# Rework of the layer-norm group order and statistics placement, the mixer work interleaving, and the start-up weight loads and input casts

A Trainium2 kernel in raw Bass for eight cores, reviewed for correctness before it was run.

## The reference

~~~python
import jax, jax.numpy as jnp
from jax import lax
import numpy as np
D_MODEL = 2048
BATCH = 4
SEQ = 2048
DEPTH = 4
DEC_BATCH = 128
DEC_SEQ = 8
PAST_LEN = 16384
PAGE_SIZE = 128
POOL_WIDTH = D_MODEL // 4
POOL_WINDOWS = (2, 4, 8, 16)
POOL_GROUPS = len(POOL_WINDOWS)
POOL_GROUP_DIM = POOL_WIDTH // POOL_GROUPS
POOL_HIST = max(POOL_WINDOWS) - 1
GMLP_WIDTH = D_MODEL // 2
GMLP_HEADS = 8
GMLP_HEAD_DIM = GMLP_WIDTH // GMLP_HEADS
CHUNK = 128
CONV_WIDTH = D_MODEL // 4
CONV_K = 3
CONV_HIST = CONV_K - 1
MIX_WIDTH = POOL_WIDTH + GMLP_WIDTH + CONV_WIDTH
IN_WIDTH = POOL_WIDTH + 2 * GMLP_WIDTH + 3 * CONV_WIDTH
IN_SPLITS = (POOL_WIDTH, POOL_WIDTH + GMLP_WIDTH, POOL_WIDTH + 2 * GMLP_WIDTH,
             POOL_WIDTH + 2 * GMLP_WIDTH + CONV_WIDTH, POOL_WIDTH + 2 * GMLP_WIDTH + 2 * CONV_WIDTH)
D_FF = 4 * D_MODEL
ALPHA = (2 * DEPTH) ** 0.25
BETA = (8 * DEPTH) ** -0.25
LN_EPS = 1e-5
kernel_name = 'hybrid_pool_gmlp_conv_decoder_step'
def _layernorm(x, g, b):
    xf = x.astype(jnp.float32)
    mu = jnp.mean(xf, axis=-1, keepdims=True)
    var = jnp.mean(jnp.square(xf - mu), axis=-1, keepdims=True)
    y = (xf - mu) * lax.rsqrt(var + LN_EPS) * g.astype(jnp.float32) + b.astype(jnp.float32)
    return y.astype(x.dtype)
def _pool_mixer(p, p_hist, pos0, w_pool, pool_scale):
    L = p.shape[1]
    ext = jnp.concatenate([p_hist, p], axis=1)
    ext32 = ext.astype(jnp.float32)
    csum = jnp.concatenate([jnp.zeros_like(ext32[:, :1]), jnp.cumsum(ext32, axis=1)], axis=1)
    end = csum[:, POOL_HIST + 1:POOL_HIST + 1 + L]
    pos = pos0 + jnp.arange(L)
    means = []
    for g, w in enumerate(POOL_WINDOWS):
        cs = slice(g * POOL_GROUP_DIM, (g + 1) * POOL_GROUP_DIM)
        start = csum[:, POOL_HIST + 1 - w:POOL_HIST + 1 - w + L, cs]
        count = jnp.minimum(w, pos + 1).astype(jnp.float32)[None, :, None]
        means.append((end[..., cs] - start) / count)
    pooled = jnp.concatenate(means, axis=-1).astype(p.dtype)
    d = (pooled - p).reshape(p.shape[0], L, POOL_GROUPS, POOL_GROUP_DIM)
    out = jnp.einsum('blgc,gce->blge', d, w_pool).reshape(p.shape[0], L, POOL_WIDTH)
    return out * pool_scale, ext[:, -POOL_HIST:]
def _spatial_gate(u, v, w_s, b_s):
    B_, L, _ = v.shape
    Lp = -(-L // CHUNK) * CHUNK
    vp = v if Lp == L else jnp.pad(v, ((0, 0), (0, Lp - L), (0, 0)))
    v5 = vp.reshape(B_, Lp // CHUNK, CHUNK, GMLP_HEADS, GMLP_HEAD_DIM)
    mask = jnp.tril(jnp.ones((CHUNK, CHUNK), w_s.dtype))
    mixed = jnp.einsum('hij,bcjhd->bcihd', w_s * mask, v5) + jnp.transpose(b_s)[:, :, None]
    mixed = mixed.reshape(B_, Lp, GMLP_WIDTH)[:, :L]
    return u * mixed
def _short_conv(z, z_hist, w_conv):
    L = z.shape[1]
    ext = jnp.concatenate([z_hist, z], axis=1)
    y = w_conv[0] * ext[:, 0:L]
    for k in range(1, CONV_K):
        y = y + w_conv[k] * ext[:, k:k + L]
    return y, ext[:, -CONV_HIST:]
def _layer(x, pool_hist, conv_hist, pos0, w_in, w_pool, pool_scale, ln_v_g, ln_v_b, w_s, b_s,
           w_conv, w_out, ln1_g, ln1_b, w_ff1, w_ff2, ln2_g, ln2_b):
    proj = jnp.einsum('bld,de->ble', x, w_in)
    p, u, v, gate_b, gate_c, z = jnp.split(proj, IN_SPLITS, axis=-1)
    a_out, pool_new = _pool_mixer(p, pool_hist, pos0, w_pool, pool_scale)
    u = jax.nn.gelu(u)
    v = _layernorm(jax.nn.gelu(v), ln_v_g, ln_v_b)
    b_out = _spatial_gate(u, v, w_s, b_s)
    conv_y, conv_new = _short_conv(gate_c * z, conv_hist, w_conv)
    c_out = gate_b * conv_y
    mix = jnp.concatenate([a_out, b_out, c_out], axis=-1)
    h = _layernorm(ALPHA * x + jnp.einsum('ble,ed->bld', mix, w_out), ln1_g, ln1_b)
    f = jnp.einsum('blf,fd->bld', jnp.square(jax.nn.relu(jnp.einsum('bld,df->blf', h, w_ff1))), w_ff2)
    x = _layernorm(ALPHA * h + f, ln2_g, ln2_b)
    return x, pool_new, conv_new, v
def setup_inputs(seed: int = 0) -> dict:
    key = jax.random.key(seed)
    ks = jax.random.split(key, 20)
    nrm = jax.random.normal
    return {
        'x_prompt': nrm(ks[0], (BATCH, SEQ, D_MODEL), jnp.float32),
        'x_sample': nrm(ks[1], (DEC_BATCH, DEC_SEQ, D_MODEL), jnp.float32),
        'state_pool': nrm(ks[2], (DEPTH, DEC_BATCH, POOL_HIST, POOL_WIDTH), jnp.float32),
        'state_conv': nrm(ks[3], (DEPTH, DEC_BATCH, CONV_HIST, CONV_WIDTH), jnp.float32),
        'w_in': nrm(ks[4], (DEPTH, D_MODEL, IN_WIDTH), jnp.float32) * D_MODEL ** -0.5,
        'w_pool': nrm(ks[5], (DEPTH, POOL_GROUPS, POOL_GROUP_DIM, POOL_GROUP_DIM), jnp.float32) * POOL_GROUP_DIM ** -0.5,
        'pool_scale': 1.0 + 0.1 * nrm(ks[6], (DEPTH, POOL_WIDTH), jnp.float32),
        'ln_v_g': 1.0 + 0.05 * nrm(ks[7], (DEPTH, GMLP_WIDTH), jnp.float32),
        'ln_v_b': 0.02 * nrm(ks[8], (DEPTH, GMLP_WIDTH), jnp.float32),
        'w_s': nrm(ks[9], (DEPTH, GMLP_HEADS, CHUNK, CHUNK), jnp.float32) * CHUNK ** -0.5,
        'b_s': 1.0 + 0.1 * nrm(ks[10], (DEPTH, GMLP_HEADS, CHUNK), jnp.float32),
        'w_conv': nrm(ks[11], (DEPTH, CONV_K, CONV_WIDTH), jnp.float32) * CONV_K ** -0.5,
        'w_out': nrm(ks[12], (DEPTH, MIX_WIDTH, D_MODEL), jnp.float32) * (MIX_WIDTH ** -0.5 * BETA),
        'ln1_g': 1.0 + 0.05 * nrm(ks[13], (DEPTH, D_MODEL), jnp.float32),
        'ln1_b': 0.02 * nrm(ks[14], (DEPTH, D_MODEL), jnp.float32),
        'w_ff1': nrm(ks[15], (DEPTH, D_MODEL, D_FF), jnp.float32) * D_MODEL ** -0.5,
        'w_ff2': nrm(ks[16], (DEPTH, D_FF, D_MODEL), jnp.float32) * (D_FF ** -0.5 * BETA),
        'ln2_g': 1.0 + 0.05 * nrm(ks[17], (DEPTH, D_MODEL), jnp.float32),
        'ln2_b': 0.02 * nrm(ks[18], (DEPTH, D_MODEL), jnp.float32),
    }
def reference(x_prompt, x_sample, state_pool, state_conv, w_in, w_pool, pool_scale, ln_v_g, ln_v_b,
              w_s, b_s, w_conv, w_out, ln1_g, ln1_b, w_ff1, w_ff2, ln2_g, ln2_b):
    xp, xs = x_prompt, x_sample
    nb = xp.shape[0]
    pool_p, conv_p, pool_s, conv_s, chunk_v_s = [], [], [], [], []
    for l in range(DEPTH):
        wl = (w_in[l], w_pool[l], pool_scale[l], ln_v_g[l], ln_v_b[l], w_s[l], b_s[l], w_conv[l],
              w_out[l], ln1_g[l], ln1_b[l], w_ff1[l], w_ff2[l], ln2_g[l], ln2_b[l])
        hist_pool0 = jnp.zeros((nb, POOL_HIST, POOL_WIDTH), xp.dtype)
        hist_conv0 = jnp.zeros((nb, CONV_HIST, CONV_WIDTH), xp.dtype)
        xp, pn, cn, _ = _layer(xp, hist_pool0, hist_conv0, 0, *wl)
        pool_p.append(pn)
        conv_p.append(cn)
        xs, pn, cn, vs = _layer(xs, state_pool[l], state_conv[l], PAST_LEN, *wl)
        pool_s.append(pn)
        conv_s.append(cn)
        chunk_v_s.append(vs)
    return (xp, xs, jnp.stack(pool_p), jnp.stack(conv_p), jnp.stack(pool_s), jnp.stack(conv_s), jnp.stack(chunk_v_s))
~~~

## The kernel before

This version passed the check below.

Parts that the change does not touch are left out, as marked.

~~~python
import bisect
from contextlib import ExitStack
import numpy as np
import concourse.bass as bass
import concourse.mybir as mybir
from concourse.bass_utils import run_bass_kernel_spmd
F32 = mybir.dt.float32
BF16 = mybir.dt.bfloat16
AF = mybir.ActivationFunctionType
ALU = mybir.AluOpType
DEPTH = 4
D = 2048
ALPHA = (2 * DEPTH) ** 0.25
EPS = 1e-5
WINDOWS = (2, 4, 8, 16)
TIN = 1296
XO = 16
TX = TIN - XO
C_T, C_E, C_OWN, C_S = 16, 128, 144, 1168
P_START = (0, 112, 128, 128)
O_START = (16, 128, 128, 128)
GB = ((0, 400), (400, 784), (784, 1296))
ORDER = (2, 1, 0)
NWB = 176
NSLOT = 10
NV = 96
def group_of(c):
    for g, (a, b) in enumerate(GB):
        if a <= c < b:
            return g
def groups(start):
    return {g: (max(a, start), b) for g, (a, b) in enumerate(GB)}
class Eng:
    def __init__(self, h, sem, name):
        self.h, self.sem, self.name = h, sem, name
        self.instrs = []
        self.inc_idx = []
        self.inc_val = {}
        self.n_inc = 0
        self.waited = {}
        self.eager = False
    def ensure_inc(self, idx):
        k = bisect.bisect_left(self.inc_idx, idx)
        if k < len(self.inc_idx):
            return self.inc_val[self.inc_idx[k]]
        self.n_inc += 1
# ... lines 47 to 61 left out
class DSem:
    def __init__(self, sem, name):
        self.sem, self.name, self.count = sem, name, 0
class Rot:
    def __init__(self, items):
        self.items, self.i = items, 0
    def next(self):
        it = self.items[self.i % len(self.items)]
        self.i += 1
        return it
class Cells:
    def __init__(self):
        self.w = {}
        self.r = {}
        self.base = {}
        self.memo = {}
    def place(self, name, byte, size):
        self.base[name] = (byte, size)
    def of(self, x):
        if isinstance(x, tuple):
# ... lines 82 to 84 left out
        got = self.memo.get(key)
        if got is None:
            byte, size = self.base[x.tensor.name]
            row = dims[0][0]
            starts = [x.offset % row]
# ... lines 90 to 132 left out
def build(depth=DEPTH):
    nc = bass.Bass("TRN2", target_bir_lowering=False)
    def din(name, shape):
        return nc.dram_tensor(name, list(shape), F32, kind="ExternalInput").ap()
    def dout(name, shape):
        return nc.dram_tensor(name, list(shape), F32, kind="ExternalOutput").ap()
# ... lines 139 to 165 left out
    xs_d = nc.dram_tensor("xspill", [128, 16, TX], F32, kind="Internal").ap()
    with ExitStack() as es:
        def sem(name):
            return es.enter_context(nc.semaphore(name))
        PE = Eng(nc.tensor, sem("s_pe"), "pe")
        ACT = Eng(nc.scalar, sem("s_act"), "act")
        DVE = Eng(nc.vector, sem("s_dve"), "dve")
        POOL = Eng(nc.gpsimd, sem("s_pool"), "pool")
        SP = Eng(nc.sync, sem("s_sp"), "sp")
        ACT.eager = True
        DVE.eager = True
        cells = Cells()
        def dsem(name):
            return DSem(sem(name), name)
        lo_sb = (nc.sbuf_base + 63) // 64 * 64
        arena = es.enter_context(nc.sbuf_tensor("arena", [128, (nc.sbuf_usable_end - lo_sb) // 64 * 16], F32))
        top = {'at': lo_sb}
        def at(name, shape, dt, byte):
            t = nc.alloc_sbuf_tensor_at(name, [128] + list(shape), dt, offset=byte)
            cells.place(t.name, byte, 4 if dt == F32 else 2)
            return t
        def sb(name, shape, dt=F32):
# ... lines 188 to 193 left out
        X = sb("X", [16, TX])
        x_byte = cells.base[X.name][0]
        actg = {g: sb(f"act{g}", [16, GB[g][1] - GB[g][0]], BF16) for g in (2, 1, 0)}
        mixT = sb("mixT", [16, TX], BF16)
        mix_byte = cells.base[mixT.name][0]
        wsl = sb("wsl", [NSLOT, 16, 128], BF16)
        rn0 = [sb("rnA", [512]), sb("rnB", [512])]
        onesf = sb("onesf", [128])
        onesb = sb("onesb", [128], BF16)
        rn_byte = cells.base[rn0[0].name][0]
        tril = at("tril_t", [128], F32, rn_byte)
        blk = at("blk_t", [128], F32, rn_byte + 512)
# ... lines 206 to 224 left out
        vg = at("vg", [1024], F32, x_byte + 22528 + 16384)
        vbeta = at("vbeta", [1024], F32, x_byte + 22528 + 20480)
        gcb = [at(f"gcb{i}", [TIN], F32, x_byte + 22528 + i * 5248) for i in range(2)]
        czb = [at(f"czb{i}", [TIN], F32, x_byte + 22528 + 10496 + i * 5248) for i in range(2)]
        vtm = at("vtm", [10, 1024], BF16, x_byte + 47104)
        WT = at("WT", [8, 128], BF16, x_byte + 67584)
        CB = at("CB", [8, 128], F32, x_byte + 69632)
        CBs = at("CBs", [8, 128], F32, x_byte + 73728)
        wpool = at("wpool_t", [4, 128], BF16, x_byte + 77824)
        CBE = at("CBE", [8, 16], F32, x_byte + 78848)
        WE = at("WE", [8, 16], BF16, x_byte + 79360)
        eb = at("eb", [32], F32, x_byte + 79616)
        WTs = at("WTs", [8, 128], BF16, x_byte + 79872)
        ce = at("ce", [18], F32, x_byte + 22400)
        ey = at("ey", [16], F32, x_byte + 5184)
        ssum = [at(f"ssum{i}", [C_S], F32, mix_byte + 8 * TX + i * 4736) for i in range(2)]
        xst = {2: at("xst2", [16, 512], F32, mix_byte), 1: at("xst1", [16, 384], F32, x_byte),
               0: at("xst0", [16, 400], F32, x_byte + 24576)}
        a0 = cells.base[actg[0].name][0]
        a1 = cells.base[actg[1].name][0]
        sacc, qacc, o = {}, {}, 0
        for g in (2, 1, 0):
            n = (GB[g][1] - GB[g][0]) * 4
            sacc[g] = at(f"sacc{g}", [n // 4], F32, a0 + o)
            qacc[g] = at(f"qacc{g}", [n // 4], F32, a0 + o + n)
            o += 2 * n
        sq12 = Rot([at(f"sqt{i}", [512], F32, a1 + i * 2048) for i in range(2)])
        sq0 = Rot([at("sqt2", [400], F32, a0 + o)])
        sqt = {2: sq12, 1: sq12, 0: sq0}
        rn = {2: rn0, 0: rn0, 1: [at("rnC", [512], F32, a0), at("rnD", [512], F32, a0 + 2048)]}
        banks = Rot([(es.enter_context(nc.psum_tensor(f"pb_{i}", [128, 512], F32)), ('ps', i)) for i in range(8)])
        def op(eng, fn, reads=(), writes=(), acc=False, force=False):
            for d in cells.deps(reads, () if acc else writes):
                eng.wait_for(d)
            eng.instrs.append(fn())
            idx = len(eng.instrs) - 1
            if eng.eager or force:
                eng.ensure_inc(idx)
            cells.mark(('e', eng, idx), reads, writes)
        def dma(q, out, in_, ds, reads=(), writes=()):
            for d in cells.deps(reads, writes):
                q.wait_for(d)
            q.h.dma_start(out=out, in_=in_).then_inc(ds.sem, 16)
            ds.count += 16
            cells.mark(('d', ds, ds.count), reads, writes)
        def act(out, in_, func, reads, writes, bias=None, scale=None):
            kw = {}
            if bias is not None:
                kw['bias'] = bias
            if scale is not None:
                kw['scale'] = scale
            op(ACT, lambda: nc.scalar.activation(out=out, in_=in_, func=func, **kw), reads, writes)
        def tt(out, in0, in1, o_, reads, writes):
            op(DVE, lambda: nc.vector.tensor_tensor(out=out, in0=in0, in1=in1, op=o_), reads, writes)
        def ts(out, in0, s1, s2, o0, o1, reads, writes):
            kw = {'scalar1': s1, 'scalar2': s2, 'op0': o0}
            if s2 is not None:
                kw['op1'] = o1
            op(DVE, lambda: nc.vector.tensor_scalar(out=out, in0=in0, **kw), reads, writes)
        def stt(out, in0, scalar, in1, o0, o1, reads, writes):
            op(DVE, lambda: nc.vector.scalar_tensor_tensor(out=out, in0=in0, scalar=scalar, in1=in1, op0=o0, op1=o1),
               reads, writes)
        def vcopy(out, in_, reads, writes):
            op(DVE, lambda: nc.vector.tensor_copy(out=out, in_=in_), reads, writes)
        def mm(out, lhsT, rhs, start, stop, reads, bank, first):
            op(PE, lambda: nc.tensor.matmul(out, lhsT, rhs, start=start, stop=stop), reads, [bank], acc=not first,
               force=bool(stop))
        wds = [dsem(f"wds{i}") for i in range(NSLOT)]
        nblk = depth * NWB
        wst = {'issue': 0, 'use': 0}
        def w_issue():
            b = wst['issue']
            if b >= nblk:
                return
            s = b % NSLOT
            dma(POOL, wsl[:, s].rearrange("p a b -> p (a b)"), wb_d[b], wds[s], writes=[wsl[:, s]])
            wst['issue'] += 1
        def w_get():
            b = wst['use']
            wst['use'] += 1
            return b % NSLOT
        def actc(dc, c0, c1):
            g = group_of(c0)
            return actg[g][:, dc, c0 - GB[g][0]:c1 - GB[g][0]]
        def mixc(k, c0, c1):
            return mixT[:, k, c0 - XO:c1 - XO]
        def xc(k, c0, c1):
            return X[:, k, c0 - XO:c1 - XO]
        def fm(s, c0, c1, src, ks):
            pt, bk = banks.next()
            for i, k in enumerate(ks):
                lw, rh = wsl[:, s, k, :], src(k, c0, c1)
                mm(pt[:, 0:c1 - c0], lw, rh, i == 0, i == 15, [lw, rh], bk, i == 0)
            return pt, bk
        def fm4(places, c0, c1):
            got = [banks.next() for _ in range(4)]
            for k in range(16):
                for i, (pt, bk) in enumerate(got):
                    lw, rh = wsl[:, places[i], k, :], actc(k, c0, c1)
                    mm(pt[:, 0:c1 - c0], lw, rh, k == 0, k == 15, [lw, rh], bk, k == 0)
            return got
        K16 = list(range(16))
        KW = [0, 1, 2, 3, 4, 5, 8, 9, 10, 11, 12, 13, 14, 15, 6, 7]
        xin_ds = [[dsem(f"xin{g}_{q}") for q in range(4)] for g in range(3)]
        for g in ORDER:
            if g < 2:
                SP.wait_for(('d', xin_ds[g + 1][3], 16))
            for q in range(4):
                d = xst[g][:, 4 * q:4 * q + 4, :]
                dma(SP, d, xg_d[g][:, 4 * q:4 * q + 4, :], xin_ds[g][q], writes=[d])
        cst = dsem("cst")
        for dst, src in ((vecs[:, 0], vec_d[:, 0:NV]), (rc0[:], rc0_d), (flag[:, 0:2], flag_d), (onesf[:], ones_d)):
            dma(SP, dst, src, cst, writes=[dst])
        for dst in (vecs[:, 0], rc0[:], flag[:, 0:2], onesf[:]):
            for c in cells.of(dst):
                cells.w[c] = ('d', cst, cst.count)
        def vec(l, i):
            return vecs[:, l % 2, i:i + 1]
# ... lines 343 to 352 left out
        def q_flush():
            while pend:
                q, s_ = pend.pop()
                tt(q, q, s_, ALU.add, [q, s_], [q])
        def stat_acc(e, g, c0, c1, off):
            n = c1 - c0
            x, s_, q = xc(e, c0, c1), sacc[g][:, 0:n], qacc[g][:, 0:n]
            ro = [] if off is None else [off]
            if e == 0:
                if off is None:
                    vcopy(s_, x, [x], [s_])
                else:
                    ts(s_, x, off, None, ALU.add, None, [x] + ro, [s_])
                act(q, x, AF.Square, [x] + ro, [q], bias=off)
                return
            if off is None:
                tt(s_, x, s_, ALU.add, [x, s_], [s_])
            else:
                stt(s_, x, off, s_, ALU.add, ALU.add, [x, s_] + ro, [s_])
            q_flush()
            sq = sqt[g].next()[:, 0:n]
            act(sq, x, AF.Square, [x] + ro, [sq], bias=off)
            pend.append((q, sq))
        def ln_stats(g, c0, c1):
            n = c1 - c0
            s_, q = sacc[g][:, 0:n], qacc[g][:, 0:n]
            pm, bm = banks.next()
            mm(pm[:, 0:n], onesf[:], s_, True, True, [onesf[:], s_], bm, True)
            pq, bq = banks.next()
            mm(pq[:, 0:n], onesf[:], q, True, True, [onesf[:], q], bq, True)
            a, b = rn[g][0][:, 0:n], rn[g][1][:, 0:n]
            m2 = sqt[g].next()[:, 0:n]
            act(m2, pm[:, 0:n], AF.Square, [bm], [m2])
            act(a, pm[:, 0:n], AF.Copy, [bm], [a])
            tt(b, pq[:, 0:n], m2, ALU.subtract, [bq, m2], [b])
            ts(b, b, 0.0, None, ALU.max, None, [b], [b])
            act(b, b, AF.Ln, [b, epst[:, 0:1]], [b], bias=epst[:, 0:1], scale=1.0)
            act(b, b, AF.Exp, [b], [b], scale=-0.5)
            stt(a, a, -1.0, b, ALU.mult, ALU.mult, [a, b], [a])
        def ln_items(l, g, c0, c1, off, gi, bi, after=None):
            n = c1 - c0
            a, b = rn[g][0][:, 0:n], rn[g][1][:, 0:n]
            def piece(c):
                x = xc(c, c0, c1)
                def scale():
                    if off is None:
                        tt(x, x, b, ALU.mult, [x, b], [x])
                    else:
                        o_ = off(c)
                        stt(x, x, o_, b, ALU.add, ALU.mult, [x, b, o_], [x])
                def shift():
                    tt(x, x, a, ALU.add, [x, a], [x])
                    gg, bb = vec(l, gi + c), vec(l, bi + c)
                    if after == 'y':
                        act(x, x, AF.Identity, [x, gg, bb], [x], scale=gg, bias=bb)
                    else:
                        h = actc(c, c0, c1)
                        act(h, x, AF.Identity, [x, gg, bb], [h], scale=gg, bias=bb)
                    if after is not None and c % 4 == 3:
                        after_dma(l, g, c // 4, c0, c1, after)
                return scale, shift
            return [piece(c) for c in range(16)]
        def after_dma(l, g, q, c0, c1, what):
            src = X[:, 4 * q:4 * q + 4, c0 - XO:c1 - XO]
            if what == 'y':
                dma(SP, y_d[:, 4 * q:4 * q + 4, c0 - C_E:c1 - C_E], src, y_ds[g], reads=[src])
            else:
                s0 = max(c0, O_START[l + 1])
                src = X[:, 4 * q:4 * q + 4, s0 - XO:c1 - XO]
                dma(SP, xs_d[:, 4 * q:4 * q + 4, s0 - XO:c1 - XO], src, spill_ds[q][g], reads=[src],
                    writes=[('xs', c, g) for c in range(4 * q, 4 * q + 4)])
        todo = []
        def drain(k):
            while k > 0 and todo:
                n = min(k, 2, len(todo))
                now = [todo.pop(0) for _ in range(n)]
                for scale, _ in now:
                    scale()
                for _, shift in now:
                    shift()
                k -= n
        def tail(og, src, ks, resid, accum, items, rate=(1, 1, 2), order=ORDER):
            places = [w_get() for _ in range(8)]
            prev = None
            for gi, g in enumerate(order):
                c0, c1 = og[g]
                for i in range(8):
                    pt, bk = fm(places[i], c0, c1, src, ks)
                    if gi == 2:
                        w_issue()
                    now = [todo.pop(0) for _ in range(min(rate[gi], len(todo)))]
                    for scale, _ in now:
                        scale()
                    resid(8 + i, g, c0, c1, pt, bk)
                    for _, shift in now:
                        shift()
                    accum(8 + i, g, c0, c1)
                    if prev is not None and i == 2:
                        p0, p1 = og[prev]
                        ln_stats(prev, p0, p1)
                        todo.extend(items(prev, p0, p1))
                q_flush()
                prev = g
            return prev
        def head(og, sink, last, items):
            places = [w_get() for _ in range(8)]
            for gi, g in enumerate(ORDER):
                c0, c1 = og[g]
                if last is not None:
                    drain(len(todo) - (16 if gi < 2 else 0))
                if gi < 2:
                    for i, (pt, bk) in enumerate(fm4(places, c0, c1)):
                        sink(i, c0, c1, pt, bk)
                if last is not None:
                    drain(6)
                for i in range(4 if gi < 2 else 0, 8):
                    if last is not None:
                        if gi == 0 and i == 6:
                            p0, p1 = items[1][last]
                            ln_stats(last, p0, p1)
                            todo.extend(items[0](last, p0, p1))
                        drain(3)
                    pt, bk = fm(places[i], c0, c1, actc, K16)
                    if gi == 2:
                        w_issue()
                    sink(i, c0, c1, pt, bk)
        def load_layer(l):
            dma(SP, histt[:].rearrange("p a b c -> p a (b c)"), hist_d[l], dd["hist_i"], writes=[histt[:]])
            f = "p a b -> p (a b)"
            for d, src, n in ((tril, tril_d, "tril_i"), (blk, blk_d, "blk_i")):
                dma(SP, d[:], src, dd[n], writes=[d[:]])
            dma(SP, maskE[:].rearrange(f), maskE_d, dd["me_i"], writes=[maskE[:]])
            dma(SP, CB[:].rearrange(f), wsT_d[l], dd["wst_i"], writes=[CB[:]])
            dma(SP, CBs[:].rearrange(f), wsTp_d[l], dd["wsp_i"], writes=[CBs[:]])
            dma(SP, CBE[:].rearrange(f), wsE_d[l], dd["wse_i"], writes=[CBE[:]])
            dma(SP, vg[:], lnv_g[l:l + 1, :].partition_broadcast(128), dd["vg_i"], writes=[vg[:]])
            dma(SP, vbeta[:], lnv_b[l:l + 1, :].partition_broadcast(128), dd["vb_i"], writes=[vbeta[:]])
            dma(SP, czs[:].rearrange("p a b c -> p (a b c)"), sconv_d[l], dd["sconv_i"], writes=[czs[:]])
            if l + 1 < depth:
                d = vecs[:, (l + 1) % 2]
                dma(SP, d, vec_d[:, (l + 1) * NV:(l + 2) * NV], dd["vec_i"], writes=[d])
            dma(POOL, wpool[:].rearrange(f), wpool_d[l], dd["wpool_i"], writes=[wpool[:]])
        def mix_weights(l):
            tt(WT[:], CB[:], tril[:].unsqueeze(1).broadcast_to([128, 8, 128]), ALU.mult, [CB[:], tril[:]], [WT[:]])
# ... lines 497 to 499 left out
            f = "p a b -> p (a b)"
            dma(SP, CBE[:].rearrange(f), bsE_d[l:l + 1, :].partition_broadcast(128), dd["bse_i"], writes=[CBE[:]])
            dma(SP, CB[:].rearrange(f), bs_d[l:l + 1, :].partition_broadcast(128), dd["bs_i"], writes=[CB[:]])
            dma(SP, CBs[:].rearrange(f), bss_d[l:l + 1, :].partition_broadcast(128), dd["bss_i"], writes=[CBs[:]])
        def mix_bias(l):
            for wt, cb in ((WT, CB), (WTs, CBs)):
                for half in range(2):
                    pt, bk = banks.next()
                    rh = wt[:, half * 4:half * 4 + 4, :]
                    mm(pt[:, :], onesb[:], rh, True, True, [onesb[:], rh], bk, True)
                    for j in range(4):
                        h = half * 4 + j
                        c, b = cb[:, h, :], vec(l, V_LVB + h)
                        stt(c, pt[:, j * 128:(j + 1) * 128], b, c, ALU.mult, ALU.add, [bk, c, b], [c])
            pt, bk = banks.next()
            mm(pt[:, 0:128], onesb[:], WE[:], True, True, [onesb[:], WE[:]], bk, True)
            for h in range(8):
                c, b = CBE[:, h, :], vec(l, V_LVB + h)
                stt(c, pt[:, h * 16:(h + 1) * 16], b, c, ALU.mult, ALU.add, [bk, c, b], [c])
        def u_sink(i, c0, c1, pt, bk):
            o_ = mixc(8 + i, c0, c1)
            act(o_, pt[:, 0:c1 - c0], AF.Gelu_apprx_tanh, [bk], [o_])
        def before_e(l, dst, src, n):
            own = src[:, C_S - n:C_S]
            if l < 2:
                i0, f0, f1 = src[:, C_E - n:C_E], flag[:, 0:1], flag[:, 1:2]
                ts(dst, i0, f0, None, ALU.mult, None, [i0, f0], [dst])
                stt(dst, own, f1, dst, ALU.mult, ALU.add, [own, f1, dst], [dst])
            else:
                vcopy(dst, own, [own], [dst])
        def pool_proj(l, gi, s):
            p0, o0 = P_START[l], O_START[l]
            buf = pb[gi % 2]
            pg = groups(p0)
            for g in ORDER:
                c0, c1 = pg[g]
                pt, bk = fm(s, c0, c1, actc, K16)
                d = buf[:, c0:c1]
                act(d, pt[:, 0:c1 - c0], AF.Copy, [bk], [d])
            w = WINDOWS[gi]
            before_e(l, eb[:, 0:15], buf, 15)
            d, e = eb[:, 15:31], buf[:, C_E:C_OWN]
# ... lines 542 to 544 left out
            d = buf[:, C_S - 15:C_S]
            e = ptail[:, gi * 16:gi * 16 + 15]
            vcopy(e, d, [d], [e])
            ps_ = histt[:, gi]
# ... lines 549 to 576 left out
            stt(o_.rearrange("p (s t) -> p s t", t=8), i0, 1.0 / w, i1, ALU.mult, ALU.subtract, [i0, i1], [o_])
        def pool_map(l, gi):
            og = groups(O_START[l])
            for g in ORDER:
# ... lines 581 to 586 left out
        def v_stage(l):
# ... lines 588 to 593 left out
            for ci, ch in enumerate(chunks):
# ... lines 595 to 627 left out
                for i, (kind, vi, c) in enumerate(ch):
# ... lines 629 to 631 left out
                    if kind == 'S':
# ... lines 633 to 635 left out
                        dma(SP, chunkv_d[l], x, dd["chv_o"], reads=[x])
        def b_head(l, h):
            og = groups(O_START[l])
            for g in ORDER:
# ... lines 640 to 655 left out
                for vi, wt, cb, n, c, e in segs:
                    lw = vtm[0:n, vi, h * 128:(h + 1) * 128]
                    mm(pt[:, c - c0:e - c0], lw, wt, True, True, [lw, wt], bk, c == c0)
                gs = vec(l, V_LVG + h)
                runs = []
                for vi, wt, cb, n, c, e in segs:
# ... lines 662 to 665 left out
                for b, c, e, own in runs:
                    d = pt[:, c - c0:e - c0]
                    nt = (e - c) // 128
                    if own and nt > 1:
                        d3 = d.rearrange("p (t i) -> p t i", i=128)
                        b3 = b.unsqueeze(1).broadcast_to([128, nt, 128])
                        stt(d3, d3, gs, b3, ALU.mult, ALU.add, [bk, b, gs], [bk])
                    else:
                        stt(d, d, gs, b, ALU.mult, ALU.add, [bk, b, gs], [bk])
                u = mixc(8 + h, c0, c1)
                tt(u, pt[:, 0:c1 - c0], u, ALU.mult, [bk, u], [u])
        def c_gate(l, e, s):
            for g in ORDER:
                c0, c1 = groups(P_START[l])[g]
                pt, bk = fm(s, c0, c1, actc, K16)
                d = gcb[e % 2][:, c0:c1]
                act(d, pt[:, 0:c1 - c0], AF.Copy, [bk], [d])
        def c_z(l, e, s):
            p0, o0 = P_START[l], O_START[l]
            cz, y = czb[e % 2], gcb[e % 2]
            for g in ORDER:
                c0, c1 = groups(p0)[g]
                pt, bk = fm(s, c0, c1, actc, K16)
                d, i1 = cz[:, c0:c1], y[:, c0:c1]
                tt(d, pt[:, 0:c1 - c0], i1, ALU.mult, [bk, i1], [d])
# ... lines 691 to 718 left out
            stt(o_.rearrange("p (s t) -> p s t", t=8), i0, w[2], ysm[:], ALU.mult, ALU.add, [i0, w[2], ysm[:]], [o_])
        def c_out(l, e, s):
            og = groups(O_START[l])
            for g in ORDER:
                c0, c1 = og[g]
                pt, bk = fm(s, c0, c1, actc, K16)
                d, i1 = mixc(4 + e, c0, c1), gcb[e % 2][:, c0:c1]
                tt(d, pt[:, 0:c1 - c0], i1, ALU.mult, [bk, i1], [d])
        def reload(l, q):
            o0 = O_START[l]
            d = X[:, 2 * q:2 * q + 2, o0 - XO:]
            if l == 0:
                dma(SP, d, xres_d[:, 2 * q:2 * q + 2, :], rel_ds[q], writes=[d])
            else:
                dma(SP, d, xs_d[:, 2 * q:2 * q + 2, o0 - XO:], rel_ds[q],
                    reads=[('xs', c, g) for c in (2 * q, 2 * q + 1) for g in range(3)], writes=[d])
        op(DVE, lambda: nc.vector.memset(epst[:], EPS), [], [epst[:]])
        op(DVE, lambda: nc.vector.memset(ptail[:], 0.0), [], [ptail[:]])
        for _ in range(8):
            w_issue()
        POOL.wait_for(('d', xin_ds[0][3], 16))
        for _ in range(NSLOT - 8):
            w_issue()
        for g in ORDER:
            for k in range(0, 16, 2):
                s, d = xst[g][:, k:k + 2, :], actg[g][:, k:k + 2, :]
                if k % 4:
                    act(d, s, AF.Copy, [s], [d])
                else:
                    vcopy(d, s, [s], [d])
        ts(onesb[:], onesf[:], 2048.0, None, ALU.mult, None, [onesf[:]], [onesb[:]])
        def alphas(l):
            for k, gi in enumerate((V_LN1G, V_LN2G)):
                o_, i0 = agab[:, l % 2, 32 * k:32 * k + 32], vecs[:, l % 2, gi:gi + 32]
                ts(o_, i0, ALPHA, None, ALU.mult, None, [i0], [o_])
        alphas(0)
        def layer(l, last, ln2):
            o0 = O_START[l]
            og = groups(o0)
            final = l == depth - 1
            head(og, u_sink, last, ln2)
            load_layer(l)
            pool_proj(l, 0, w_get())
            w_issue()
            v_stage(l)
            for gi in range(1, 4):
                pool_proj(l, gi, w_get())
                w_issue()
                if gi == 1:
                    mix_bias(l)
            dma(SP, ptail_d[l], ptail[:], dd["pt_o"], reads=[ptail[:]])
            dma(SP, pools_d[l], histt[:].rearrange("p a b c -> p a (b c)"), dd["pl_o"], reads=[histt[:]])
            work = [lambda h=h: b_head(l, h) for h in range(8)]
            work[3:3] = [lambda g=g: pool_map(l, g) for g in range(4)]
            work.pop(0)()
            for half in range(2):
                for e in (2 * half, 2 * half + 1):
                    for block in (c_gate, c_z):
                        block(l, e, w_get())
                        w_issue()
                        work.pop(0)()
                for j in range(2):
                    c_out(l, 2 * half + j, w_get())
                    w_issue()
                    if work:
                        work.pop(0)()
            dma(SP, ctail_d[l], ctail[:], dd["ct_o"], reads=[ctail[:]])
            dma(SP, convs_d[l], czs[:].rearrange("p a b c -> p (a b c)"), dd["cv_o"], reads=[czs[:]])
            for q in range(8):
                reload(l, q)
            if final:
                a2 = cells.base[actg[2].name][0]
                rn_last = [at("rnE", [512], F32, a2), at("rnF", [512], F32, a2 + 2048)]
            off1 = None if l == 0 else (lambda c: aga(l - 1, 48 + c))
            def out_resid(e, g, c0, c1, pt, bk):
                x, p = xc(e, c0, c1), pt[:, 0:c1 - c0]
                if l == 0:
                    stt(x, x, ALPHA, p, ALU.mult, ALU.add, [bk, x], [x])
                else:
                    a = aga(l - 1, 32 + e)
                    stt(x, x, a, p, ALU.mult, ALU.add, [bk, x, a], [x])
            def out_accum(e, g, c0, c1):
                stat_acc(e, g, c0, c1, None if off1 is None else off1(e))
            for e in range(8):
                s = w_get()
                for g in ORDER:
                    c0, c1 = og[g]
                    pt, bk = fm(s, c0, c1, mixc, KW)
                    out_resid(e, g, c0, c1, pt, bk)
                    out_accum(e, g, c0, c1)
                w_issue()
            def ln1_items(g, c0, c1):
                return ln_items(l, g, c0, c1, off1, V_LN1G, V_LN1B)
            last = tail(og, mixc, KW, out_resid, out_accum, ln1_items)
            def h_sink(i, c0, c1, pt, bk):
                p, o_ = pt[:, 0:c1 - c0], mixc(i, c0, c1)
                act(p, p, AF.Relu, [bk], [bk])
                act(o_, p, AF.Square, [bk], [o_])
            def ff2_evict(sq):
                def go(e, g, c0, c1, pt, bk):
                    x, p = xc(e, c0, c1), pt[:, 0:c1 - c0]
                    if sq == 0:
                        a = aga(l, e)
                        stt(x, x, a, p, ALU.mult, ALU.add, [bk, x, a], [x])
                    elif sq == 1:
                        a = aga(l, 16 + e)
                        stt(x, p, a, x, ALU.add, ALU.add, [bk, x, a], [x])
                    else:
                        tt(x, p, x, ALU.add, [bk, x], [x])
                return go
            def ff2_accum(e, g, c0, c1):
                stat_acc(e, g, c0, c1, None)
            def ln2_items(g, c0, c1):
                return ln_items(l, g, c0, c1, None, V_LN2G, V_LN2B, after='y' if final else 'xs')
            for sq in range(4):
                n1 = 0
                if sq == 0:
                    head(og, h_sink, last, (ln1_items, og))
                    n1 = 8
                for i in range(n1, 16):
                    s = w_get()
                    for g in ORDER:
                        c0, c1 = og[g]
                        pt, bk = fm(s, c0, c1, actc, K16)
                        h_sink(i, c0, c1, pt, bk)
                    w_issue()
                if sq == 1 and not final:
                    alphas(l + 1)
                ev = ff2_evict(sq)
                for e in range(16 if sq < 3 else 8):
                    s = w_get()
                    for g in ORDER:
                        c0, c1 = og[g]
                        pt, bk = fm(s, c0, c1, mixc, K16)
                        ev(e, g, c0, c1, pt, bk)
                        if sq == 3:
                            ff2_accum(e, g, c0, c1)
                    w_issue()
            if final:
                rn[1] = rn_last
            last = tail(og, mixc, K16, ff2_evict(3), ff2_accum, ln2_items, (1, 1, 1) if final else (1, 1, 2), (0, 1, 2) if final else ORDER)
            return last, (ln2_items, og)
        last, ln2 = None, None
        for l in range(depth):
            last, ln2 = layer(l, last, ln2)
        drain(len(todo) - 12)
        c0, c1 = ln2[1][last]
        ln_stats(last, c0, c1)
        todo.extend(ln2[0](last, c0, c1))
        drain(len(todo))
        for n in ("chv_o", "pl_o", "cv_o", "pt_o", "ct_o"):
            SP.wait_for(('d', dd[n], dd[n].count))
        for ds in y_ds:
            SP.wait_for(('d', ds, ds.count))
    return nc
def make_in_maps(inp, depth=DEPTH):
    f32 = np.float32
    xp, xs = inp['x_prompt'], inp['x_sample']
    jj, ii = np.meshgrid(np.arange(128), np.arange(128), indexing='ij')
# ... lines 878 to 881 left out
    wsTp = np.tile(w_s[:, :, :8, :8].transpose(0, 3, 1, 2), (1, 16, 1, 16)).reshape(depth, 128, 1024)
    bs = inp['b_s'][:depth].reshape(depth, 1024)
    bss = np.tile(inp['b_s'][:depth, :, :8], (1, 1, 16)).reshape(depth, 1024)
    blocks = np.empty((depth * NWB, 128, 16, 128), f32)
    n = 0
    mixrow = list(range(0, 4)) + list(range(12, 16)) + list(range(4, 12))
    def put(cols, order=None):
        nonlocal n
        for i in range(0, cols.shape[1], 128):
            b = cols[:, i:i + 128].reshape(16, 128, 128)
            if order is not None:
                b = b[order]
            blocks[n] = b.transpose(1, 0, 2)
            n += 1
    for l in range(depth):
# ... lines 897 to 901 left out
        put(wi[:, p_ + 128:p_ + 512])
        for half in range(2):
            for e in (2 * half, 2 * half + 1):
                put(wi[:, gc_ + 128 * e:gc_ + 128 * (e + 1)])
                put(wi[:, z_ + 128 * e:z_ + 128 * (e + 1)])
            put(wi[:, gb_ + 256 * half:gb_ + 256 * (half + 1)])
        put(inp['w_out'][l], mixrow)
        for s in range(4):
# ... lines 910 to 922 left out
    }
    shared = {k: np.ascontiguousarray(v, dtype=f32) for k, v in shared.items()}
    maps = []
    for c in range(8):
        seq, half = c // 2, c % 2
        x = np.zeros((TIN, D), f32)
        if half == 1:
            x[0:C_OWN] = xp[seq, 1024 - C_OWN:1024]
        else:
            x[C_E:C_OWN] = xp[seq, 1024:1040]
        x[C_OWN:C_S] = xp[seq, half * 1024:(half + 1) * 1024]
        x[C_S:] = xs[c * 16:(c + 1) * 16].reshape(128, D)
        xt = x.T.reshape(16, 128, TIN).transpose(1, 0, 2)
# ... lines 936 to 1012 left out
~~~

## The change

The change makes every layer-norm tail and the head after it walk the column groups in the order 0, 1, 2. The sums, squares and scratch move into the group-2 activation buffer, which is the last to be rewritten, so the special case for the final layer goes away. The pool maps and gate heads are spread differently between the convolution blocks. At start-up the first four weight blocks arrive in quarters and each group's cast is issued just before it is needed, so the first matmuls can start sooner.

~~~diff
--- before.py
+++ after.py
@@ -20,8 +20,9 @@
 P_START = (0, 112, 128, 128)
 O_START = (16, 128, 128, 128)
 GB = ((0, 400), (400, 784), (784, 1296))
 ORDER = (2, 1, 0)
+LN_ORDER = (0, 1, 2)
 NWB = 176
 NSLOT = 10
 NV = 96
 def group_of(c):
@@ -239,20 +240,19 @@
         ey = at("ey", [16], F32, x_byte + 5184)
         ssum = [at(f"ssum{i}", [C_S], F32, mix_byte + 8 * TX + i * 4736) for i in range(2)]
         xst = {2: at("xst2", [16, 512], F32, mix_byte), 1: at("xst1", [16, 384], F32, x_byte),
                0: at("xst0", [16, 400], F32, x_byte + 24576)}
-        a0 = cells.base[actg[0].name][0]
-        a1 = cells.base[actg[1].name][0]
+        a2 = cells.base[actg[2].name][0]
         sacc, qacc, o = {}, {}, 0
         for g in (2, 1, 0):
-            n = (GB[g][1] - GB[g][0]) * 4
-            sacc[g] = at(f"sacc{g}", [n // 4], F32, a0 + o)
-            qacc[g] = at(f"qacc{g}", [n // 4], F32, a0 + o + n)
+            n = min(512, GB[g][1] - max(GB[g][0], XO)) * 4
+            sacc[g] = at(f"sacc{g}", [n // 4], F32, a2 + o)
+            qacc[g] = at(f"qacc{g}", [n // 4], F32, a2 + o + n)
             o += 2 * n
-        sq12 = Rot([at(f"sqt{i}", [512], F32, a1 + i * 2048) for i in range(2)])
-        sq0 = Rot([at("sqt2", [400], F32, a0 + o)])
-        sqt = {2: sq12, 1: sq12, 0: sq0}
-        rn = {2: rn0, 0: rn0, 1: [at("rnC", [512], F32, a0), at("rnD", [512], F32, a0 + 2048)]}
+        sqt = Rot([at(f"sqt{i}", [512], F32, a2 + o + i * 2048) for i in range(2)])
+        assert o + 4096 <= 16384
+        s0 = cells.base[sacc[0].name][0]
+        rn = {0: rn0, 2: rn0, 1: [at("rnC", [384], F32, s0), at("rnD", [384], F32, s0 + 1536)]}
         banks = Rot([(es.enter_context(nc.psum_tensor(f"pb_{i}", [128, 512], F32)), ('ps', i)) for i in range(8)])
         def op(eng, fn, reads=(), writes=(), acc=False, force=False):
             for d in cells.deps(reads, () if acc else writes):
                 eng.wait_for(d)
@@ -369,9 +369,9 @@
                 tt(s_, x, s_, ALU.add, [x, s_], [s_])
             else:
                 stt(s_, x, off, s_, ALU.add, ALU.add, [x, s_] + ro, [s_])
             q_flush()
-            sq = sqt[g].next()[:, 0:n]
+            sq = sqt.next()[:, 0:n]
             act(sq, x, AF.Square, [x] + ro, [sq], bias=off)
             pend.append((q, sq))
         def ln_stats(g, c0, c1):
             n = c1 - c0
@@ -380,9 +380,9 @@
             mm(pm[:, 0:n], onesf[:], s_, True, True, [onesf[:], s_], bm, True)
             pq, bq = banks.next()
             mm(pq[:, 0:n], onesf[:], q, True, True, [onesf[:], q], bq, True)
             a, b = rn[g][0][:, 0:n], rn[g][1][:, 0:n]
-            m2 = sqt[g].next()[:, 0:n]
+            m2 = sqt.next()[:, 0:n]
             act(m2, pm[:, 0:n], AF.Square, [bm], [m2])
             act(a, pm[:, 0:n], AF.Copy, [bm], [a])
             tt(b, pq[:, 0:n], m2, ALU.subtract, [bq, m2], [b])
             ts(b, b, 0.0, None, ALU.max, None, [b], [b])
@@ -430,18 +430,18 @@
                     scale()
                 for _, shift in now:
                     shift()
                 k -= n
-        def tail(og, src, ks, resid, accum, items, rate=(1, 1, 2), order=ORDER):
+        def tail(og, src, ks, resid, accum, items):
             places = [w_get() for _ in range(8)]
             prev = None
-            for gi, g in enumerate(order):
+            for gi, g in enumerate(LN_ORDER):
                 c0, c1 = og[g]
                 for i in range(8):
                     pt, bk = fm(places[i], c0, c1, src, ks)
                     if gi == 2:
                         w_issue()
-                    now = [todo.pop(0) for _ in range(min(rate[gi], len(todo)))]
+                    now = [todo.pop(0) for _ in range(min(1, len(todo)))]
                     for scale, _ in now:
                         scale()
                     resid(8 + i, g, c0, c1, pt, bk)
                     for _, shift in now:
@@ -455,18 +455,24 @@
                 prev = g
             return prev
         def head(og, sink, last, items):
             places = [w_get() for _ in range(8)]
-            for gi, g in enumerate(ORDER):
+            order = ORDER if last is None else LN_ORDER
+            if last is None:
+                cast(order[0])
+            for gi, g in enumerate(order):
                 c0, c1 = og[g]
                 if last is not None:
                     drain(len(todo) - (16 if gi < 2 else 0))
-                if gi < 2:
-                    for i, (pt, bk) in enumerate(fm4(places, c0, c1)):
-                        sink(i, c0, c1, pt, bk)
+                for i, (pt, bk) in enumerate(fm4(places, c0, c1)):
+                    sink(i, c0, c1, pt, bk)
+                    if gi == 2:
+                        w_issue()
                 if last is not None:
                     drain(6)
-                for i in range(4 if gi < 2 else 0, 8):
+                elif gi < 2:
+                    cast(order[gi + 1])
+                for i in range(4, 8):
                     if last is not None:
                         if gi == 0 and i == 6:
                             p0, p1 = items[1][last]
                             ln_stats(last, p0, p1)
@@ -733,14 +739,20 @@
                 dma(SP, d, xs_d[:, 2 * q:2 * q + 2, o0 - XO:], rel_ds[q],
                     reads=[('xs', c, g) for c in (2 * q, 2 * q + 1) for g in range(3)], writes=[d])
         op(DVE, lambda: nc.vector.memset(epst[:], EPS), [], [epst[:]])
         op(DVE, lambda: nc.vector.memset(ptail[:], 0.0), [], [ptail[:]])
-        for _ in range(8):
+        for q in range(4):
+            for s in range(4):
+                k = slice(4 * q, 4 * q + 4)
+                dma(POOL, wsl[:, s, k, :].rearrange("p a b -> p (a b)"), wb_d[s][:, 512 * q:512 * q + 512], wds[s],
+                    writes=[wsl[:, s, k, :]])
+        wst['issue'] = 4
+        for _ in range(4):
             w_issue()
         POOL.wait_for(('d', xin_ds[0][3], 16))
         for _ in range(NSLOT - 8):
             w_issue()
-        for g in ORDER:
+        def cast(g):
             for k in range(0, 16, 2):
                 s, d = xst[g][:, k:k + 2, :], actg[g][:, k:k + 2, :]
                 if k % 4:
                     act(d, s, AF.Copy, [s], [d])
@@ -767,29 +779,25 @@
                 if gi == 1:
                     mix_bias(l)
             dma(SP, ptail_d[l], ptail[:], dd["pt_o"], reads=[ptail[:]])
             dma(SP, pools_d[l], histt[:].rearrange("p a b c -> p a (b c)"), dd["pl_o"], reads=[histt[:]])
-            work = [lambda h=h: b_head(l, h) for h in range(8)]
-            work[3:3] = [lambda g=g: pool_map(l, g) for g in range(4)]
-            work.pop(0)()
+            def heads(*hs):
+                return [lambda h=h: b_head(l, h) for h in hs]
+            def maps(*gs):
+                return [lambda g=g: pool_map(l, g) for g in gs]
+            other = [[], heads(0), heads(1), heads(2), maps(0) + heads(3), maps(1) + heads(4),
+                     maps(2) + heads(5), maps(3), heads(6), heads(7), [], []]
             for half in range(2):
-                for e in (2 * half, 2 * half + 1):
-                    for block in (c_gate, c_z):
-                        block(l, e, w_get())
-                        w_issue()
-                        work.pop(0)()
-                for j in range(2):
-                    c_out(l, 2 * half + j, w_get())
+                e = 2 * half
+                for block, ch in ((c_gate, e), (c_z, e), (c_gate, e + 1), (c_z, e + 1), (c_out, e), (c_out, e + 1)):
+                    block(l, ch, w_get())
                     w_issue()
-                    if work:
-                        work.pop(0)()
+                    for piece in other.pop(0):
+                        piece()
             dma(SP, ctail_d[l], ctail[:], dd["ct_o"], reads=[ctail[:]])
             dma(SP, convs_d[l], czs[:].rearrange("p a b c -> p (a b c)"), dd["cv_o"], reads=[czs[:]])
             for q in range(8):
                 reload(l, q)
-            if final:
-                a2 = cells.base[actg[2].name][0]
-                rn_last = [at("rnE", [512], F32, a2), at("rnF", [512], F32, a2 + 2048)]
             off1 = None if l == 0 else (lambda c: aga(l - 1, 48 + c))
             def out_resid(e, g, c0, c1, pt, bk):
                 x, p = xc(e, c0, c1), pt[:, 0:c1 - c0]
                 if l == 0:
@@ -853,11 +861,9 @@
                         ev(e, g, c0, c1, pt, bk)
                         if sq == 3:
                             ff2_accum(e, g, c0, c1)
                     w_issue()
-            if final:
-                rn[1] = rn_last
-            last = tail(og, mixc, K16, ff2_evict(3), ff2_accum, ln2_items, (1, 1, 1) if final else (1, 1, 2), (0, 1, 2) if final else ORDER)
+            last = tail(og, mixc, K16, ff2_evict(3), ff2_accum, ln2_items)
             return last, (ln2_items, og)
         last, ln2 = None, None
         for l in range(depth):
             last, ln2 = layer(l, last, ln2)
~~~

## The check

The check is the build for the chip, then a run in the instruction-level simulator with its race detector on. The run must end, and the outputs must be finite and agree with the reference within bounds. The ways it can end:

A. it passes
B. a data race: two accesses to the same memory (SBUF, PSUM or DRAM) that nothing orders, a PSUM bank conflict among them
C. a semaphore race: a wait that different increments can meet, or an increment or clear that is not ordered with a wait and can change what the wait sees
D. deadlock or hang: instructions wait on each other for ever, whether the build finds the cycle, the simulator stops, or the run times out
E. NaN or inf turns up in an output or on the way
F. wrong values: finite, but they differ from the reference by more than the check allows
G. a read of memory that was never written or still holds another tile's data, or an access out of bounds
H. the build refuses the kernel: no space, an operand or instruction that the hardware rules do not allow, or a check of the builder such as low-precision accumulation
I. the chip stops the program with an error

## The review, before the run

Ordering between conflicting accesses comes from `cells`. Each access waits for earlier conflicting accesses in program order, so two questions matter: is the program order right, and does each recorded wait value prove what it claims?

**Start-up weight loads (least trusted).** The new loop issues 16 DMAs on POOL. For each quarter `q` and slot `s` in 0..3 it writes `wsl[:, s, k, :]` and increments `wds[s]`.
- `dma` records `('d', ds, ds.count)`, so quarters 0 to 3 of one slot carry counts 16, 32, 48 and 64 on one semaphore.
- The quarters touch disjoint cells and the slots start empty. `cells.deps` therefore returns nothing, and POOL issues all four without a wait between them.
- In the first head, `fm4` reads `wsl[:, places[i], k, :]` one `k` at a time. PE waits for `wds[s]` >= 16 at k=0, 32 at k=4, 48 at k=8 and 64 at k=12.

With four DMAs in flight, a count of 16 can be made up of increments from any of them. The Trainium skill's page "DMA: Bandwidth & Descriptors" says that a DMA's engines finish independently. It adds that an intermediate wait on a shared semaphore can pass before the earlier DMA has landed, and that being on one queue does not order completions. Only the wait for 64 is sound.

The rest of the kernel avoids this pattern:
- `xin_ds` has one semaphore per group and quarter, and `spill_ds[q][g]` is split the same way.
- The four `cst` loads share a semaphore, but their cells are rewritten to `('d', cst, cst.count)`, so only the full count is awaited.
- `y_ds[g]` is waited on only at its total.
- Previously each `wds[s]` had one DMA in flight, because the next write to a slot waits for the matmuls that read it.

Coarse cells could hide the intermediate waits if one cell spanned a whole 4096-byte slot. Tensors such as `eb` (128 bytes) and `WE` (256 bytes) packed side by side suggest much finer cells.

**Statistics in act2.** Offsets are sacc2 0, qacc2 2048, sacc1 4096, qacc1 5632, sacc0 7168, qacc0 8704, and sqt 10240 and 12288. They end at 14336, within 16384. Group 0 is at most 384 wide because `O_START` is at least 16. Accumulation starts only after the last matmul that reads `actg`. Safe.

**rn reuse.** rnC and rnD cover sacc0 and qacc0, which `ln_stats(0)` has already consumed. Items in the tail:
- 16 are added in group 1 and 5 popped, leaving 11.
- 3 are popped in group 2, then 16 added, then 5 popped, leaving 19: 3 of group 0 and 16 of group 1.

In the head, `drain(3)` finishes group 0 before `ln_stats(2)` rewrites `rn0`. The later drains finish group 1 before gi=1 reads act1. Group-2 items follow in FIFO order, so they overwrite rnC and rnD only after their last use. In the final layer `drain(7)` also clears group 0 first. Safe.

**sqt rotation.** A pending square holds one of the two tiles and `m2` takes the other. `q_flush` runs before the held tile comes round again. Safe.

**Casts.** `cast(2)` precedes the `u_sink` writes to mixT rows 8 and up, which overlap xst2. `cast(1)` and `cast(0)` read X before `load_layer` touches it. Each cast precedes its group's matmuls. Safe.

**Weight slots in head.** At gi=2 the four `w_issue` calls follow all `fm4` reads of those slots, and the other four follow each `fm`. That is eight issues for eight gets, and start-up still issues ten. Safe.

**Mixer work.** `other` has 12 entries for 12 pops and holds eight heads and four maps. Block order matches the packed weights. `gcb` and `czb` end at x_byte+43456, below `vtm` at 47104. Safe.

**Deadlock, shapes, PSUM.** Every wait points backwards in program order. Each quarter copy is [128, 512] on both sides, and the f32-to-bf16 cast stays on POOL. `fm4` uses four separate tracked banks.

The values would probably be right if DMAs landed in order, so the fault should be reported as a wait that several increments can satisfy.

Chances: A 16%, B 6%, C 69%, D 2%, E 1%, F 3%, G 2%, H 1%, I 0%.

Forecast: C

## The result

The version failed with a semaphore race.

~~~text
SemaphoreRace: PE (I-174) waits for semaphore $105 wds0 >= 16, which can be met by Pool (I-131) (incremented it to 16) and also by Pool (I-143) (incremented it to 64): on hardware the wait may pass after either.
~~~

## The repair

A later version passed the same check. Against the failing version:

~~~diff
--- before.py
+++ after.py
@@ -735,47 +735,51 @@
             d = X[:, 2 * q:2 * q + 2, o0 - XO:]
             if l == 0:
                 dma(SP, d, xres_d[:, 2 * q:2 * q + 2, :], rel_ds[q], writes=[d])
             else:
                 dma(SP, d, xs_d[:, 2 * q:2 * q + 2, o0 - XO:], rel_ds[q],
                     reads=[('xs', c, g) for c in (2 * q, 2 * q + 1) for g in range(3)], writes=[d])
         op(DVE, lambda: nc.vector.memset(epst[:], EPS), [], [epst[:]])
         op(DVE, lambda: nc.vector.memset(ptail[:], 0.0), [], [ptail[:]])
         for q in range(4):
+            wq = dsem(f"wq{q}")
             for s in range(4):
-                k = slice(4 * q, 4 * q + 4)
-                dma(POOL, wsl[:, s, k, :].rearrange("p a b -> p (a b)"), wb_d[s][:, 512 * q:512 * q + 512], wds[s],
-                    writes=[wsl[:, s, k, :]])
+                d = wsl[:, s, 4 * q:4 * q + 4, :]
+                dma(POOL, d.rearrange("p a b -> p (a b)"), wb_d[s][:, 512 * q:512 * q + 512], wq, writes=[d])
+            for s in range(4):
+                for c in cells.of(wsl[:, s, 4 * q:4 * q + 4, :]):
+                    cells.w[c] = ('d', wq, wq.count)
         wst['issue'] = 4
         for _ in range(4):
             w_issue()
         POOL.wait_for(('d', xin_ds[0][3], 16))
         for _ in range(NSLOT - 8):
             w_issue()
         def cast(g):
             for k in range(0, 16, 2):
                 s, d = xst[g][:, k:k + 2, :], actg[g][:, k:k + 2, :]
                 if k % 4:
                     act(d, s, AF.Copy, [s], [d])
                 else:
                     vcopy(d, s, [s], [d])
-        ts(onesb[:], onesf[:], 2048.0, None, ALU.mult, None, [onesf[:]], [onesb[:]])
         def alphas(l):
             for k, gi in enumerate((V_LN1G, V_LN2G)):
                 o_, i0 = agab[:, l % 2, 32 * k:32 * k + 32], vecs[:, l % 2, gi:gi + 32]
                 ts(o_, i0, ALPHA, None, ALU.mult, None, [i0], [o_])
-        alphas(0)
         def layer(l, last, ln2):
             o0 = O_START[l]
             og = groups(o0)
             final = l == depth - 1
             head(og, u_sink, last, ln2)
             load_layer(l)
+            if l == 0:
+                ts(onesb[:], onesf[:], 2048.0, None, ALU.mult, None, [onesf[:]], [onesb[:]])
+                alphas(0)
             pool_proj(l, 0, w_get())
             w_issue()
             v_stage(l)
             for gi in range(1, 4):
                 pool_proj(l, gi, w_get())
                 w_issue()
                 if gi == 1:
                     mix_bias(l)
             dma(SP, ptail_d[l], ptail[:], dd["pt_o"], reads=[ptail[:]])
~~~

## Which parts matter

Each of these was run through the same check:

- only the part of the repair at lines 744 to 747 (from `for s in range(4):`) of the failing version: passed the check
- only the part of the repair at lines 761 to 761 (from `ts(onesb[:], onesf[:], 2048.0, None, ALU.mult, None, [onesf[:]], [ones`) of the failing version: failed with a semaphore race, as before
- only the part of the repair at lines 766 to 766 (from `alphas(0)`) of the failing version: failed with a semaphore race, as before
- only the part of the repair at lines 773 to 773 (from `pool_proj(l, 0, w_get())`) of the failing version: failed with a semaphore race, as before

## Why

The fault lies in the new start-up loop. For each quarter `q` and slot `s` it runs `dma(POOL, wsl[:, s, k, :]..., wb_d[s][:, 512 * q:512 * q + 512], wds[s], ...)`. Each slot therefore receives four DMAs on the one semaphore `wds[s]`. `dma` records the completion of each as `('d', ds, ds.count)`, so the four quarters of a slot are marked 16, 32, 48 and 64.

Nothing separates those four DMAs. They write disjoint parts of slots that nothing has used yet, so `cells.deps` has no reason to make Pool wait between them, and all four can be in flight together.

The tool's numbers agree with this. The loop issues four DMAs per quarter, one per slot. If the sixteen are numbered without gaps, slot 0's DMAs are 131, 135, 139 and 143. I-131 is then quarter 0 of slot 0, which takes `wds0` to 16. I-143 is quarter 3 of slot 0, twelve places later, which takes it to 64.

The waiter is PE. In the first `head`, `fm4` starts with `i` = 0, `k` = 0 and reads `wsl[:, places[i], k, :]`, that is slot 0, quarter 0. Its recorded writer is count 16, which gives the wait `wds0 >= 16`. That value was meant to say that quarter 0 has landed, but increments from any of the four DMAs can bring the semaphore to 16.

By the same reasoning the waits for 32 and 48, and those on slots 1 to 3, are unsound too, while the wait for 64 is sound. The printed message names only the wait for 16 on `wds0`.

The repair at lines 744 to 747 removes the fault, and that part alone passed. It makes two changes:

- `wq = dsem(f"wq{q}")` gives each quarter its own semaphore, shared by that quarter's DMAs to the four slots.
- After the four are issued, `cells.w[c] = ('d', wq, wq.count)` rewrites the recorded writer of every cell in that quarter to the final count, 64.

PE now waits for 64 on `wq0` before it reads any of quarter 0. Four DMAs of 16 are the only increments on that semaphore, so 64 can be reached only when all four have completed. This is a cure and not a silencing: the wait now proves that the data has landed.

The two changes belong together. With `wq` but no rewrite, slot 0 would still wait for 16 on a semaphore with four DMAs in flight. With the rewrite still on `wds[s]` and left inside the quarter loop, the counts would again be 16, 32, 48 and 64; moved after the last quarter, it would make each slot wait for all four of its quarters at `k` = 0. The latter would be sound, but it would lose the early start. Neither half was run alone.

The rest of the repair has nothing to do with the fault. It moves the `onesb` scaling and `alphas(0)` from before the layers to after the first `head`. The parts at lines 761, 766 and 773 each failed with the same race when run alone.

The evidence does not settle whether stale weights would have been read in this simulator run. It also does not show which other waits the checker would have reported had it gone on.

## On a chip

Yes: PE could multiply with weights that have not landed and give wrong values in the first layer, with no error raised. The Trainium skill's page "DMA: Bandwidth & Descriptors" says a DMA's engines finish independently and reports stale data on trn2 when two DMAs in flight share a semaphore; here four engines that have finished all four quarters would make 16 while twelve have finished none. No chip run of this kernel is shown.

## The review in hindsight

The review forecast C and named the mechanism that the tool reported. The deciding step was to write down the recorded counts, "quarters 0 to 3 of one slot carry counts 16, 32, 48 and 64 on one semaphore", and then ask whether anything held the four DMAs apart. It found nothing and concluded "Only the wait for 64 is sound."

The comparison with `cst` was also to the point. Those loads share a semaphore, but their cells are rewritten to the final count, which is the idiom the repair uses.

The one point left open was the cell size, in lines not printed. The tool's wait for 16 shows that the quarters were tracked separately. No real flaw is visible in the step that mattered.

## What to carry to other kernels

When one DMA is split into several so that a consumer can start early, look at the semaphore as well as the addresses. If the pieces share a semaphore and nothing orders them, only the wait for the full sum proves that a given piece has landed; an intermediate count can be met with increments from the other pieces. Give each piece that is awaited separately its own semaphore. Where several DMAs that nothing orders share one, check that every consumer waits for the count after the last of them.
